# A change to a kernel

A Trainium2 kernel in raw Bass. Each change is traced through the code before it is run; then its result is given, and at the end why.

## The inputs

From the reference program:

~~~python
D_MODEL = 1024
BATCH = 1
SEQ = 256
DEPTH = 2
DEC_BATCH = 8
DEC_SEQ = 4
PAST_LEN = 2048
PAGE_SIZE = 128
MLA_HEADS = 8
Q_LORA = 384
KV_LORA = 256
NOPE_DIM = 64
ROPE_DIM = 32
V_DIM = 64
ROPE_BASE = 10000.0
Q_BLOCK = 128
SSM_HEADS = 8
SSM_HEAD_DIM = 64
SSM_INNER = SSM_HEADS * SSM_HEAD_DIM
SSM_GROUPS = 2
SSM_STATE = 128
SSM_CONV = 4
SSM_CONV_DIM = SSM_INNER + 2 * SSM_GROUPS * SSM_STATE
SSD_CHUNK = 128
MIX_AB_IN = Q_LORA + KV_LORA + ROPE_DIM + SSM_INNER + SSM_CONV_DIM + SSM_HEADS
MIX_AB_OUT = MLA_HEADS * V_DIM + SSM_INNER
CONF_CH = D_MODEL
CONF_K = 31
N_EXPERTS = 16
N_GROUPS = 4
TOP_K = 2
D_EXPERT = 256
DN_ALPHA = (2 * DEPTH) ** 0.25
DN_BETA = (8 * DEPTH) ** -0.25
EPS = 1e-6
kernel_name = 'hybrid_mla_ssd_conformer_moe_step'
~~~

The reference program's inputs, by name, type and shape:

~~~text
x_prompt: float32 [1, 256, 1024]
x_sample: float32 [8, 4, 1024]
cache_ckv: float32 [1, 160, 128, 256]
cache_kpe: float32 [1, 160, 128, 32]
state_ssm: float32 [1, 8, 8, 64, 128]
state_ssm_conv: float32 [1, 8, 3, 1024]
state_conf_conv: float32 [1, 8, 30, 1024]
page_table: int32 [8, 16]
w_in_ab: float32 [1, 1024, 2216]
g_q_norm: float32 [1, 384]
g_kv_norm: float32 [1, 256]
w_uq: float32 [1, 384, 8, 96]
w_uk: float32 [1, 256, 8, 64]
w_uv: float32 [1, 256, 8, 64]
ssm_conv_w: float32 [1, 4, 1024]
ssm_conv_b: float32 [1, 1024]
ssm_dt_bias: float32 [1, 8]
ssm_a_log: float32 [1, 8]
ssm_d: float32 [1, 8]
ssm_norm_g: float32 [1, 512]
w_out_ab: float32 [1, 1024, 1024]
conf_w_in: float32 [1, 1024, 2048]
conf_b_in: float32 [1, 2048]
conf_dw_w: float32 [1, 31, 1024]
conf_dw_b: float32 [1, 1024]
conf_norm_g: float32 [1, 1024]
conf_norm_b: float32 [1, 1024]
conf_w_out: float32 [1, 1024, 1024]
conf_b_out: float32 [1, 1024]
ln_mix_g: float32 [2, 1024]
ln_mix_b: float32 [2, 1024]
ln_ffn_g: float32 [2, 1024]
ln_ffn_b: float32 [2, 1024]
w_router: float32 [1024, 16]
router_bias: float32 [16]
moe_w_gate: float32 [2, 16, 1024, 256]
moe_w_up: float32 [2, 16, 1024, 256]
moe_w_down: float32 [2, 16, 256, 1024]
~~~

## The kernel

This version passes the check below. Parts that the changes do not touch are left out, as marked.

~~~python
from contextlib import ExitStack
import numpy as np
import concourse.bass as bass
from concourse import mybir
F32 = mybir.dt.float32
I32 = mybir.dt.int32
ALU = mybir.AluOpType
ACT = mybir.ActivationFunctionType
AX = mybir.AxisListType.X
P = 128
D = 1024
KC = D // P
SEQ = 256
NB, NS = 8, 4
T = SEQ + NB * NS
TILES = ((0, 128), (128, 128), (256, 32))
H = 8
QL, R, E_PE, VD = 384, 256, 32, 64
NSTATE = 128
NP = 16
NEG = -1.0e30
# ... lines 22 to 24 left out
NE = 16
CAP = 64
MAX_EXTRA = 8
SLOT_ROWS = (NE + MAX_EXTRA) * CAP
NOBODY = 1 << 20
KW = 31
HIST = KW - 1
# ... lines 32 to 38 stand in the diff
        cols[name] = (at, at + w)
        at += w
    return cols, at
CONST, NCONST = const_layout()
def constants():
    c = np.zeros((P, NCONST), np.float32)
    i = np.arange(P)
    def put(name, value):
        a, b = CONST[name]
        value = np.asarray(value, np.float32)
        c[:value.shape[0], a:b] = value.reshape(value.shape[0], b - a)
# ... lines 50 to 56 left out
    same = (k[:, None] // NS) == (k[None, :] // NS)
# ... lines 58 to 63 left out
    for g in range(2):
        ok = ((k[None, :] // NS) == (4 * g + row_b[:, None])) & ((k[None, :] % NS) <= row_s[:, None])
        new[:, g] = np.where(ok, 0.0, NEG)
    put("mask_new", new)
# ... lines 68 to 70 left out
    inv = np.float32(10000.0) ** (-np.arange(16, dtype=np.float32) / np.float32(16))
    ang = pos.astype(np.float32)[:, :, None] * inv[None, None, :]
# ... lines 73 to 80 stand in the diff
    put("eps", np.full((P, 1), EPS))
    put("item_thr", np.broadcast_to(np.tile(np.arange(1, 5) * CAP, NE), (P, 64)))
    put("item_k", np.broadcast_to(np.arange(MAX_EXTRA), (P, MAX_EXTRA)))
    return c
def param_layout():
    widths = [("g_q", 3), ("conv_w", 32), ("conv_b", 8), ("g_y", 4), ("d_skip", 4), ("dt_bias", 8),
              ("a_log", 8), ("b_in", 16), ("dw_w", 8 * KW), ("dw_b", 8), ("gn", 8), ("bn", 8),
# ... lines 88 to 94 left out
class Chain:
    def __init__(self, engine, sem):
        self.engine, self.sem, self.count = engine, sem, 0
    def step(self, instruction):
        self.count += 1
        instruction.then_inc(self.sem, 1)
        self.engine.wait_ge(self.sem, self.count)
def hybrid_trunk(nc, a, o):
    ctx = ExitStack()
    with ctx:
        def sb(name, cols, dt=F32):
            return ctx.enter_context(nc.sbuf_tensor(name, [P, cols], dt))
        def sem(name):
            return ctx.enter_context(nc.semaphore(name))
        ps = [ctx.enter_context(nc.psum_tensor(f"bank{i}", [P, 512], F32)) for i in range(8)]
        X = sb("x_tok", 3 * D)[:].rearrange("p (t d) -> p t d", t=3)
# ... lines 111 to 115 left out
        slot_t = sb("slots", 3 * 6144)
        M = sb("mixer", 24472)
        small = sb("small", 640)
        ints = sb("ints", 64, I32)
        def cst(name, rows=P):
            lo, hi = CONST[name]
            return C[0:rows, lo:hi]
        def prm(name):
            lo, hi = PARAM[name]
            return PM[:, lo:hi]
# ... lines 126 to 132 left out
        ident, ones = cst("ident"), cst("ones")
# ... lines 134 to 170 left out
        S = at(M, 0, 2080)
# ... lines 172 to 186 left out
        ld_const, ld_x, ld_xT, ld_wtok, ld_wq, ld_hist = map(sem, (
            "ld_const", "ld_x", "ld_xT", "ld_wtok", "ld_wq", "ld_hist"))
        ld_h0, ld_wout, ld_rows = map(sem, ("ld_h0", "ld_wout", "ld_rows"))
        ring_ld = [sem(f"ring_ld{i}") for i in range(4)]
        zeroed, tok_mm, tok_kept, piece_mm, hq_kept, ch_kept = map(sem, (
            "zeroed", "tok_mm", "tok_kept", "piece_mm", "hq_kept", "ch_kept"))
        sq_ready, sum_mm, std_ready, hq_ready, kv_ready, kvT_mm, kvT_kept = map(sem, (
            "sq_ready", "sum_mm", "std_ready", "hq_ready", "kv_ready", "kvT_mm", "kvT_kept"))
        conv_ready, xb_ready, dt_z, dt_ln, dtA_ready = map(sem, (
            "conv_ready", "xb_ready", "dt_z", "dt_ln", "dtA_ready"))
        acs_kept, row_mm, seg_ready, decay_ready, e_ready = map(sem, (
            "acs_kept", "row_mm", "seg_ready", "decay_ready", "e_ready"))
        xs_mm, dx_ready, bt_mm, bt_kept, bm_ready, cb_mm, m_ready = map(sem, (
            "xs_mm", "dx_ready", "bt_mm", "bt_kept", "bm_ready", "cb_mm", "m_ready"))
        ydiag_mm, state_mm, h1_ready, yoff_mm, h2_ready, sstate_mm, sstate_kept = map(sem, (
            "ydiag_mm", "state_mm", "h1_ready", "yoff_mm", "h2_ready", "sstate_mm", "sstate_kept"))
        y_gated, y_ready = map(sem, ("y_gated", "y_ready"))
        stored = sem("stored")
        dve_step, act_step, pool_step = map(sem, ("dve_step", "act_step", "pool_step"))
        n_stored = [0]
        eps = cst("eps")
        qn_mm, q_kept, kvT_act, qa_mm, qa_act, qa_dve, qpT_mm, qpT_kept = map(sem, (
            "qn_mm", "q_kept", "kvT_act", "qa_mm", "qa_act", "qa_dve", "qpT_mm", "qpT_kept"))
        pscore_mm, pmax_ready, pexp_ready, prob_ready, probT_mm, probT_kept, po_mm, po_kept = map(sem, (
            "pscore_mm", "pmax_ready", "pexp_ready", "prob_ready", "probT_mm", "probT_kept", "po_mm",
            "po_kept"))
        s_mm, s_kept, s_new, s_max, s_exp, sT_mm, sT_kept, so_mm, so_kept, soT_mm, soT_kept = map(sem, (
            "s_mm", "s_kept", "s_new", "s_max", "s_exp", "sT_mm", "sT_kept", "so_mm", "so_kept", "soT_mm", "soT_kept"))
        slot_ld = [sem(f"slot_ld{n}") for n in range(6)]
        kv_ld = ring_ld + slot_ld[0:4]
        v_used, omla_mm, cat_kept, h2_stored, h0_stored, ckv_stored, conv_stored, ld_pages = map(sem, (
# ... lines 218 to 254 left out
        def products_attention(pe):
# ... lines 256 to 289 left out
            def prompt_scores(h):
# ... lines 291 to 293 left out
                for lo, q0, n in ((0, 0, P), (P, P, SEQ)):
# ... lines 295 to 297 left out
                    nc.tensor.matmul(b[:, lo + n - P:lo + n], ident, cst("mask_q"), start=False, stop=False,
                                     skip_group_check=True)
# ... lines 300 to 345 left out
            for g in range(2):
# ... lines 347 to 386 left out
                for m, c in enumerate(V_ORDER[g]):
                    for pg in range(2):
                        for j in range(4):
                            mm = nc.tensor.matmul(ps[4][32 * j:32 * j + 32, 0:R], PT[:, 2 * c + pg, 32 * j:32 * j + 32],
                                                  PAGES[c][:, j, pg, 0:R], start=(m == 0 and pg == 0), stop=False,
                                                  skip_group_check=True)
# ... lines 393 to 488 left out
        def dve_attention(dve, steps):
# ... lines 490 to 535 left out
            for g in range(2):
# ... lines 537 to 546 left out
                V.scalar_tensor_tensor(S[:, 2048:2080], ps[6][:, 0:32], SCALE,
                                       cst("mask_new")[:, 32 * g:32 * g + 32], ALU.mult, ALU.add).then_inc(s_new, 1)
# ... lines 549 to 560 left out
        out_mm, res_kept, ln_var, ln_std, ln_done, xt_mm, xt_kept = map(sem, (
            "out_mm", "res_kept", "ln_var", "ln_std", "ln_done", "xt_mm", "xt_kept"))
        x1_stored = sem("x1_stored")
        ln_norm = sem("ln_norm")
# ... lines 565 to 574 stand in the diff
        def ln_dve(dve, steps, s, t, nt):
            V = nc.vector
            st = LNS[0:nt, 20 * t:20 * t + 12].rearrange("p (a b) -> p a b", a=2)
            mv, rs = LNS[0:nt, 20 * t + 12:20 * t + 14], LNS[0:nt, 20 * t + 14:20 * t + 15]
            x = X[0:nt, t, :]
            for n in range(2):
                op = V.bn_stats(st[:, n, :], X[0:nt, t, n * 512:(n + 1) * 512])
# ... lines 582 to 594 left out
        def ln_act(act, s, t):
            nt = TILES[t][1]
            act.wait_ge(ln_var, 3 * s + t + 1)
            nc.scalar.activation(LNS[0:nt, 20 * t + 14:20 * t + 15], LNS[0:nt, 20 * t + 13:20 * t + 14], ACT.Sqrt,
                                 bias=cst("eps", nt)).then_inc(ln_std, 1)
        def ln_pool(pool, s, dst=None, done=None):
            G = nc.gpsimd
            pool.wait_ge(ld_rows, 32 * (s + 1))
            for t, (t0, nt) in enumerate(TILES):
                if t < 2:
                    pool.wait_ge(ln_norm, 3 * s + t + 1)
                    G.tensor_tensor(X[0:nt, t, :], X[0:nt, t, :], ROWS[0:nt, 0, :], ALU.mult).then_inc(pool_step, 1)
                    pool.wait_ge(pool_step, 2 * s + t + 1)
                    G.tensor_tensor(X[0:nt, t, :], X[0:nt, t, :], ROWS[0:nt, 1, :], ALU.add).then_inc(ln_done, 1)
                if dst is not None:
                    ln_finished(pool, s, t)
                    pool.dma_start(dst[t0:t0 + nt], X[0:nt, t, :]).then_inc(done, 16)
# ... lines 612 to 632 left out
        RT = M[:, 7936:9216]
        XG = at(M, 9216, 2, D)
        GY = at(M, 12184, 3, 2, D)
        XGT = at(xT_t, 0, 2, KC, 2 * CAP)
        yd = nc.dram_tensor("expert_rows", (SLOT_ROWS, D), F32).ap()
        xd = [nc.dram_tensor(f"x_rows{l}", (T, D), F32).ap() for l in range(2)]
        slots = [nc.dram_tensor(f"slot_tokens{l}", (SLOT_ROWS, 1), I32).ap() for l in range(2)]
        TID, DI = ints[:, 0:3], ints[:, 3:9]
        IDX, IDXX = ints[:, 9:17], ints[0:CAP, 17:17 + MAX_EXTRA]
        XE, XN = ints[:, 25:25 + MAX_EXTRA], ints[:, 33:35]
        tables_ready = sem("tables_ready")
        logit_mm, logit_exp, pick_ready, rank_mm, dest_ready, tok_scattered, xg_zero = map(sem, (
# ... lines 645 to 653 stand in the diff
                       "hs_ready": ("act", 3, 1), "ht_kept": ("act", 3, 2), "ys_kept": ("act", 3, 3),
                       "xgt_kept": ("dve", 2, 1), "hh_ready": ("dve", 2, 2)}
        def wait_extra(eng, l, step, i):
            who, n, k = EXTRA_STEPS[step]
            eng.wait_ge(EX[l][who], i * n + k)
# ... lines 659 to 665 left out
            return w_slot(15) if u else w_slot(5)
        def weights(w):
# ... lines 668 to 674 stand in the diff
                with eng.If(n_extra > 1):
                    body(1, 1)
                    with eng.Fori(1, MAX_EXTRA // 2) as q:
                        for u in range(2):
                            with eng.If(q * 2 + u < n_extra):
# ... lines 680 to 682 left out
        def loads_moe(sp, l):
# ... lines 684 to 710 left out
            for n in range(NW, NE):
                sp.wait_ge(y_mm, 16 * l + n - NW + 1)
                load(l, n)
            def body(i, u):
                e = sp.value_load(XE[0:1, bass.ds(i, 1)], min_val=0, max_val=NE - 1)
                sp.wait_ge(y_mm, 16 * l + (16 if u else 12))
# ... lines 717 to 731 left out
        def down(pe, w, b):
            _, wd = weights(w)
            for h in range(2):
                for n in range(2):
                    mm = nc.tensor.matmul(ps[6 + b][64 * n:64 * n + 64, :], HT[:, b, h * 64:h * 64 + 64],
                                          wd[:, h, n * 512:(n + 1) * 512], start=(h == 0), stop=(h == 1),
                                          skip_group_check=True)
            return mm
        def router_products(pe, l, t):
# ... lines 741 to 743 left out
            wr = prm("w_router").rearrange("p (k e) -> p k e", k=KC)
# ... lines 745 to 747 left out
            if t == 2:
                mm.then_inc(logit_mm, 1)
# ... lines 750 to 763 stand in the diff
                if N:
                    pe.wait_ge(xgt_kept, N // 2)
                gathered_transposes(pe, xb).then_inc(xT_mm, 1)
            def second_half(n):
                N, b = 16 * l + n, n % 2
                pe.wait_ge(hh_ready, N + 1)
                if N >= 2:
                    pe.wait_ge(ht_kept, N - 1)
                nc.tensor.transpose(ps[4 + b][:, 0:P], HH[:, b, :], ident).then_inc(ht_mm, 1)
                pe.wait_ge(ht_kept, N + 1)
                if N >= 2:
                    pe.wait_ge(ys_kept, N - 1)
                down(pe, w_slot(n), b).then_inc(y_mm, 1)
            transposes(0)
            for n in range(NE):
                N = 16 * l + n
                pe.wait_ge(w_ld[n % NW], w_loaded(l, n))
                pe.wait_ge(xgt_kept, N // 2 + 1)
                if N >= 2:
                    pe.wait_ge(hh_ready, N - 1)
                gate_up(pe, w_slot(n), n // 2 % 2, n % 2).then_inc(gu_mm, 1)
# ... lines 785 to 789 left out
            pe.wait_ge(ys_kept, 16 * (l + 1))
            def extra(i, u):
# ... lines 792 to 795 left out
                wait_extra(pe, l, "xgt_kept", i)
                gate_up(pe, x_slot(u), 0, 0).then_inc(x["pe"], 1)
                wait_extra(pe, l, "hh_ready", i)
                nc.tensor.transpose(ps[4][:, 0:P], HH[:, 0, :], ident).then_inc(x["pe"], 1)
                wait_extra(pe, l, "ht_kept", i)
                down(pe, x_slot(u), 0).then_inc(x["pe"], 1)
            each_extra(pe, l, extra)
        def act_moe(act, steps, l):
# ... lines 804 to 818 left out
            def second_half(n):
                N, b = 16 * l + n, n % 2
                act.wait_ge(ht_mm, N + 1)
                if N >= 2:
                    act.wait_ge(y_mm, N - 1)
                keep_ht(b).then_inc(ht_kept, 1)
                act.wait_ge(y_mm, N + 1)
                if N >= 2:
                    act.wait_ge(ystore[b], N // 2 * 32)
                keep_y(b, b).then_inc(ys_kept, 1)
                act.wait_ge(ys_kept, N + 1)
                store_y(n * CAP, b, ystore[b])
            act.wait_ge(tok_scattered, 96 * (l + 1))
            act.dma_start(IDX, slots[l][0:NE * CAP].rearrange("(n p) o -> p (n o)", p=P),
                          allow_slow_non_contiguous=True).then_inc(idx_ld, 16)
            act.dma_start(IDXX, slots[l][NE * CAP:].rearrange("(n p) o -> p (n o)", p=CAP),
                          allow_slow_non_contiguous=True).then_inc(idx_ld, 16)
            for n in range(NE):
                N = 16 * l + n
                act.wait_ge(gu_mm, N + 1)
                if N >= 2:
                    act.wait_ge(hh_ready, N - 1)
                silu(n % 2).then_inc(hs_ready, 1)
# ... lines 842 to 844 left out
            def extra(i, u):
                x = EX[l]
                wait_extra(act, l, "gu_mm", i)
                silu(0).then_inc(x["act"], 1)
                wait_extra(act, l, "ht_mm", i)
                keep_ht(0).then_inc(x["act"], 1)
                wait_extra(act, l, "y_mm", i)
# ... lines 852 to 854 left out
                wait_extra(act, l, "ys_kept", i)
                store_y(i * CAP + NE * CAP, u, x[f"ystore{u}"])
            act.wait_ge(ystore[0], 256 * (l + 1))
            act.wait_ge(ystore[1], 256 * (l + 1))
            each_extra(act, l, extra)
        def dve_moe(dve, steps, l):
# ... lines 861 to 873 stand in the diff
            dve.wait_ge(logit_exp, l + 1)
# ... lines 875 to 914 stand in the diff
            V.tensor_tensor(three[:, 4, :], three[:, 1, :], three[:, 3, :], ALU.mult)
            V.tensor_tensor(three[:, 5, :], three[:, 2, :], three[:, 3, :], ALU.mult)
            dve.wait_ge(rank_mm, l + 1)
            FL = RT[:, 600:664].rearrange("p (e j) -> p e j", e=NE)
            EXT, CUM, BASE = RT[:, 664:680], RT[:, 680:696], RT[:, 696:712]
            steps.step(V.tensor_tensor(FL, ps[7][:, 48:64].unsqueeze(2).to_broadcast([P, NE, 4]),
                                       cst("item_thr").rearrange("p (e j) -> p e j", e=NE), ALU.is_gt))
# ... lines 922 to 946 stand in the diff
                op = V.tensor_scalar(X[0:nt, t, :], X[0:nt, t, :], ALPHA, None, ALU.mult)
            steps.step(op)
# ... lines 949 to 954 left out
            def keep(n):
                N = 16 * l + n
                dve.wait_ge(xT_mm, N // 2 + 1)
                if N >= 4:
                    dve.wait_ge(gu_mm, N - 2)
                keep_xgt(n // 2 % 2).then_inc(xgt_kept, 1)
            keep(0)
            for n in range(NE):
# ... lines 963 to 965 left out
                dve.wait_ge(hs_ready, N + 1)
                if N >= 2:
                    dve.wait_ge(ht_mm, N - 1)
                gate(n % 2).then_inc(hh_ready, 1)
            def extra(i, u):
                x = EX[l]
                wait_extra(dve, l, "xT_mm", i)
                keep_xgt(0).then_inc(x["dve"], 1)
                wait_extra(dve, l, "hs_ready", i)
# ... lines 975 to 997 stand in the diff
                        ap=DI[0:nt, 2 * t + k:2 * t + k + 1], axis=0), in_=TID[0:nt, t:t + 1], in_offset=None
                        ).then_inc(tok_scattered, 16)
            pool.wait_ge(tok_scattered, 96 * (l + 1))
            pool.wait_ge(idx_ld, 32 * (l + 1))
            pool.wait_ge(x1_stored, 48 * (l + 1))
            def gather(b, rows, idx, done):
                pool.indirect_dma_start(out=XG[0:rows, b, :], out_offset=None, in_=xd[l],
                                        in_offset=bass.IndirectOffsetOnAxis(ap=idx, axis=0),
                                        bounds_check=T - 1, oob_is_err=False).then_inc(done, 16)
            for n in range(NE // 2):
# ... lines 1008 to 1013 stand in the diff
                with pool.If(n_extra > i):
                    if i:
                        pool.wait_ge(x["gat"], 16 * i)
                    if i < 2:
                        pool.wait_ge(xT_mm, 8 * l + 7 + i)
# ... lines 1019 to 1026 left out
            pool.wait_ge(ystore[1], 256 * (l + 1))
            for t, (t0, nt) in enumerate(TILES):
# ... lines 1029 to 1035 stand in the diff
                pe.wait_ge(ld_wout, 16)
# ... lines 1037 to 1046 stand in the diff
            router_products(pe, l, 1)
            router_products(pe, l, 2)
# ... lines 1049 to 1056 left out
        def dve_layer_out(dve, steps, l):
# ... lines 1058 to 1062 left out
            for t, (t0, nt) in enumerate(TILES):
                dve.wait_ge(out_mm, 3 * l + t + 1)
                for n in range(2):
                    xv = X[0:nt, t, n * 512:(n + 1) * 512]
# ... lines 1067 to 1069 left out
                if l:
                    steps.step(V.tensor_tensor(X[0:nt, t, :], X[0:nt, t, :], BOUT[0:nt], ALU.add))
# ... lines 1072 to 1081 stand in the diff
                ln_pool(pool, 1)
            else:
                ln_pool(pool, 3, o["y"], stored)
                n_stored[0] += 3
        CWO = at(M, 0, KC, D)
        VP = at(M, 8192, KC, HIST + SEQ)
# ... lines 1088 to 1094 stand in the diff
        MU, RC = M[:, 22528:22816], M[:, 22816:23104]
        BOUT = M[:, 23104:24128]
        SG = at(M, 17264, 2, T)
        diag_ready, tap_mm, prod_ready = sem("diag_ready"), sem("tap_mm"), sem("prod_ready")
# ... lines 1099 to 1105 stand in the diff
                    sp.wait_ge(zeroed, 3)
                    sp.dma_start(VS[:, :, 0:HIST, :], a["conf_hist"]).then_inc(ld_hist, 16)
# ... lines 1108 to 1116 left out
        def products_conformer(pe):
# ... lines 1118 to 1129 left out
            for k in range(KC):
                pe.wait_ge(diag_ready, k + 1)
                for j in range(PE_TAPS):
                    tap = KW - PE_TAPS + j
                    mm = nc.tensor.matmul(ps[4 + k // 2][:, k % 2 * SEQ:(k % 2 + 1) * SEQ], DIAG[:, k % 2, j, :],
# ... lines 1135 to 1146 stand in the diff
        def act_conformer(act, steps):
            bi = prm("b_in")
            dw = prm("dw_w").rearrange("p (c k) -> p c k", k=KW)
            def diagonals(k):
                for j in range(PE_TAPS):
                    tap = KW - PE_TAPS + j
# ... lines 1153 to 1162 left out
            for k in range(KC):
                if k >= 2:
# ... lines 1165 to 1176 stand in the diff
            V = nc.vector
            bi = prm("b_in")
            dw = prm("dw_w").rearrange("p (c k) -> p c k", k=KW)
            dve.wait_ge(zeroed, 3)
            dve.wait_ge(ld_hist, 32)
            def glu(k):
                dve.wait_ge(sig_ready, k + 1)
                b = ps[(2 * k) % 8]
                V.scalar_tensor_tensor(VP[:, k, HIST:], b[:, 0:SEQ], bi[:, k:k + 1], SG[:, k % 2, 0:SEQ], ALU.add, ALU.mult)
# ... lines 1186 to 1191 stand in the diff
                    return V.tensor_scalar(cp, VP[:, k, 0:SEQ], dw[:, k, 0:1], prm("dw_b")[:, k:k + 1], ALU.mult, ALU.add)
                return V.scalar_tensor_tensor(cp, VP[:, k, j:j + SEQ], dw[:, k, j:j + 1], cp, ALU.mult, ALU.add)
            glu(0)
            glu(1)
            for k in range(0, KC, 2):
                dve.wait_ge(v_ready, k + 2)
                for j in range(KW - PE_TAPS):
                    for c in (k, k + 1):
                        if j:
                            dve.wait_ge(dve_step, steps.count - 1)
                        steps.count += 1
# ... lines 1203 to 1228 stand in the diff
            G.memset(VP[:, :, 0:HIST], 0.0).then_inc(zeroed, 1)
            pool.wait_ge(ld_hist, 32)
            pool.wait_ge(glu_mm, 16)
            pool.wait_ge(v_ready, 8)
# ... lines 1233 to 1239 stand in the diff
                op.then_inc(prod_ready, 1)
            store(o["cconv_p"], VP[:, :, SEQ:SEQ + HIST], conv_stored)
# ... lines 1242 to 1244 left out
        def _(sp):
# ... lines 1246 to 1251 left out
            sp.wait_ge(zeroed, 1)
# ... lines 1253 to 1257 left out
            for t, (t0, nt) in enumerate(TILES):
                sp.dma_start(X[0:nt, t, :], a["x"][t0:t0 + nt]).then_inc(ld_x, 16)
# ... lines 1260 to 1265 left out
        def _(pe):
# ... lines 1267 to 1273 left out
            def latents():
                pe.wait_ge(sq_ready, 6)
# ... lines 1276 to 1311 left out
            for h in range(H):
# ... lines 1313 to 1318 left out
                nc.tensor.matmul(ps[h % 4][:, SEQ:T], DTA[0:32, 2, h:h + 1].to_broadcast([32, P]),
                                 cst("tri_s", 32), start=True, stop=True).then_inc(row_mm, 1)
# ... lines 1321 to 1368 left out
            pe.wait_ge(sq_ready, 7)
# ... lines 1370 to 1388 left out
        def _(act):
            steps = Chain(act, act_step)
            act.wait_ge(ld_const, 32)
            act.wait_ge(zeroed, 1)
            for t, (t0, nt) in enumerate(TILES):
                act.wait_ge(tok_kept, 3)
                op = nc.scalar.activation(T1[0:nt, t, 0:R], TK[0:nt, t, 0:R], ACT.Square, accum_out=SS[0:nt, t:t + 1])
                op.then_inc(sq_ready, 1)
            for k in range(3):
                act.wait_ge(hq_kept, k + 1)
                nc.scalar.activation(SQ[:, k, :], HQ[:, k, :], ACT.Square).then_inc(sq_ready, 1)
            act.wait_ge(sq_ready, 3)
# ... lines 1401 to 1437 left out
            nc.scalar.activation(SQ, Y, ACT.Square).then_inc(sq_ready, 1)
# ... lines 1439 to 1447 left out
        def _(dve):
            steps = Chain(dve, dve_step)
            V = nc.vector
            dve.wait_ge(zeroed, 1)
# ... lines 1452 to 1481 left out
            V.tensor_tensor(DTAM[0:32], DTA[0:32, 2, :].unsqueeze(1).to_broadcast([32, NB, 8]),
                            cst("bmask", 32).unsqueeze(2).to_broadcast([32, NB, 8]), ALU.mult).then_inc(dtA_ready, 1)
# ... lines 1484 to 1513 left out
            V.tensor_tensor(TOE[0:32, 16:24], ACS[0:32, 104:112], ACS[0:32, 96:104], ALU.subtract).then_inc(acs_kept, 1)
            for h in range(H):
# ... lines 1516 to 1519 left out
                V.scalar_tensor_tensor(L[0:32, h, SEQ:T], ps[h % 4][0:32, SEQ:T], ACS[0:32, 96 + h:97 + h],
                                       cst("mask_ssd_s", 32), ALU.subtract, ALU.add).then_inc(seg_ready, 1)
# ... lines 1522 to 1574 left out
        def _(pool):
# ... lines 1576 to 1580 left out
            G.memset(TK[:, 2, :], 0.0).then_inc(zeroed, 1)
            pool.dma_start(pages[0:1, :], a["pages"]).then_inc(ld_pages, 16)
            def store(dst, src, done=None):
                if done is None:
                    n_stored[0] += 1
                pool.dma_start(dst, src).then_inc(stored if done is None else done, 16)
# ... lines 1587 to 1591 left out
            store(o["kpe_s"], KPE[0:32, 2, :])
            pool.wait_ge(ch_kept, 12)
# ... lines 1594 to 1599 stand in the diff
            pool.wait_ge(yoff_mm, 1)
            pool.wait_ge(decay_ready, 1)
            h0v = H0.rearrange("p b (h d) -> p (b h) d", d=64)
            G.tensor_tensor(h0v, h0v, DEC[:, 16:80].unsqueeze(2).to_broadcast([P, 64, 64]), ALU.mult).then_inc(bm_ready, 1)
# ... lines 1604 to 1694 left out
~~~

## The check

Each version is built for the chip and then run in the instruction-level simulator with its race detector on. The run must end, and the outputs must be finite and agree with the reference within bounds. A version can fail by a data race, a semaphore race, a deadlock, NaN or inf, wrong values, a read of memory that it has not written, or a refusal by the build. The simulator fills memory that was never written with NaN and refuses most reads of bytes that still belong to an earlier tile.

## Change 1, to the kernel above

~~~diff
--- before.py
+++ after.py
@@ -32,7 +32,7 @@
 def const_layout():
     widths = [("ident", P), ("ones", P), ("tri", P), ("tri_strict", P), ("mask_ssd", P), ("mask_q", P),
               ("tri_s", 32), ("blk_s", 32), ("mask_ssd_s", 32), ("bmask", NB), ("mask_new", 64),
-              ("cos", 48), ("sin", 48), ("row_of", NE), ("prio16", NE), ("prio4", 4), ("valid", 3),
+              ("cos", 48), ("sin", 48), ("row_of", NE), ("base_of", NE), ("earlier", 16), ("later", 16), ("valid", 3),
               ("eps", 1), ("item_thr", 64), ("item_k", MAX_EXTRA)]
     at, cols = 0, {}
     for name, w in widths:
@@ -73,8 +73,10 @@
     put("cos", np.cos(ang))
     put("sin", np.sin(ang))
     put("row_of", np.broadcast_to(np.arange(NE) * CAP, (P, NE)))
-    put("prio16", np.broadcast_to(NE - np.arange(NE), (P, NE)))
-    put("prio4", np.broadcast_to(4 - np.arange(4), (P, 4)))
+    put("base_of", np.broadcast_to((NE - 1) * CAP - np.arange(NE) * CAP, (P, NE)))
+    four = np.arange(4)
+    put("earlier", np.broadcast_to((four[None, :] < four[:, None]).reshape(-1), (P, 16)))
+    put("later", np.broadcast_to((four[None, :] >= four[:, None]).reshape(-1), (P, 16)))
     valid = np.ones((P, 3))
     valid[32:, 2] = 0
     put("valid", valid)
@@ -565,10 +567,12 @@
         LNS = small[:, 512:572]
         def ln_finished(eng, s, t):
             eng.wait_ge(*((ln_norm, 3 * s + 3) if t == 2 else (ln_done, 2 * s + t + 1)))
-        def out_projection(pe, l, lhs, w, t):
+        def out_projection(pe, l, lhs, w, t, ready=None):
             t0, nt = TILES[t]
             for n in range(2):
                 for k in range(KC):
+                    if ready is not None and n == 0:
+                        pe.wait_ge(ready, k + 1)
                     mm = nc.tensor.matmul(ps[2 * t + n][0:nt, :], lhs[:, k, t0:t0 + nt],
                                           w[:, k, n * 512:(n + 1) * 512], start=(k == 0), stop=(k == KC - 1))
             mm.then_inc(out_mm, 1)
@@ -645,9 +649,9 @@
             "logit_mm", "logit_exp", "pick_ready", "rank_mm", "dest_ready", "tok_scattered", "xg_zero"))
         w_ld = slot_ld
         gat, ystore = [sem("gat0"), sem("gat1")], [sem("ystore0"), sem("ystore1")]
-        idx_ld, xT_mm, xgt_kept, gu_mm, hs_ready, hh_ready, ht_mm, ht_kept, y_mm, ys_kept, gy_ld = map(sem, (
-            "idx_ld", "xT_mm", "xgt_kept", "gu_mm", "hs_ready", "hh_ready", "ht_mm", "ht_kept", "y_mm", "ys_kept",
-            "gy_ld"))
+        gy_t = [sem(f"gy_t{t}") for t in range(3)]
+        idx_ld, xT_mm, xgt_kept, gu_mm, hs_ready, hh_ready, ht_mm, ht_kept, y_mm, ys_kept = map(sem, (
+            "idx_ld", "xT_mm", "xgt_kept", "gu_mm", "hs_ready", "hh_ready", "ht_mm", "ht_kept", "y_mm", "ys_kept"))
         EX = [{k: sem(f"extra{l}_{k}") for k in ("w_ld0", "w_ld1", "gat", "pe", "act", "dve", "ystore0", "ystore1")}
               for l in range(2)]
         EXTRA_STEPS = {"xT_mm": ("pe", 4, 1), "gu_mm": ("pe", 4, 2), "ht_mm": ("pe", 4, 3), "y_mm": ("pe", 4, 4),
@@ -668,7 +672,7 @@
             return (w[:, 0:4096].rearrange("p (k h f) -> p k h f", k=KC, h=2),
                     w[:, 4096:6144].rearrange("p (h d) -> p h d", h=2))
         def each_extra(eng, l, body):
-            eng.wait_ge(dest_ready, l + 1)
+            eng.wait_ge(dest_ready, 2 * l + 2)
             n_extra = eng.value_load(XN[0:1, l:l + 1], min_val=0, max_val=MAX_EXTRA)
             with eng.If(n_extra > 0):
                 body(0, 0)
@@ -750,14 +754,16 @@
         def products_moe(pe, l):
             pe.wait_ge(pick_ready, l + 1)
             picks = RT[:, 0:48].rearrange("p (t e) -> p t e", t=3)
-            for t in range(3):
-                for u in range(t + 1):
-                    nc.tensor.matmul(ps[7][:, t * NE:(t + 1) * NE], cst("tri_strict") if u == t else ones,
-                                     picks[:, u, :], start=(u == 0), stop=(u == t))
+            nc.tensor.matmul(ps[7][:, 0:NE], cst("tri_strict"), picks[:, 0, :], start=True, stop=True,
+                             skip_group_check=True)
             for u in range(3):
-                mm = nc.tensor.matmul(ps[7][:, 48:64], ones, picks[:, u, :], start=(u == 0), stop=(u == 2))
+                nc.tensor.matmul(ps[7][:, (u + 1) * NE:64].rearrange("p (t e) -> p t e", e=NE), ones,
+                                 picks[:, u, :].unsqueeze(1).to_broadcast([P, 3 - u, NE]), start=(u == 0), stop=False,
+                                 skip_group_check=True)
+            mm = nc.tensor.matmul(ps[7][:, NE:48], cst("tri_strict"), RT[:, NE:48], start=False, stop=True,
+                                  skip_group_check=True)
             mm.then_inc(rank_mm, 1)
-            pe.wait_ge(dest_ready, l + 1)
+            pe.wait_ge(dest_ready, 2 * l + 2)
             def transposes(n):
                 N, xb = 16 * l + n, n // 2 % 2
                 pe.wait_ge(gat[xb], 16 * (N // 4 + 1))
@@ -861,13 +867,25 @@
             V = nc.vector
             t3 = lambda off, n=NE: RT[:, off:off + 3 * n].rearrange("p (t e) -> p t e", t=3)
             M12, EXPL, PR, SEL = t3(0), t3(48), t3(96), t3(144)
-            O1, O2, W16, SM = t3(192), t3(240), t3(288), t3(336)
-            four = RT[:, 384:384 + 8 * 12].rearrange("p (n g) -> p n g", n=8)
+            O1, O2, W16, PLACE = t3(192), t3(240), t3(288), t3(336)
+            G12, GPLACE, GSUM = RT[:, 384:396], RT[:, 396:408], RT[:, 408:420]
             three = RT[:, 480:480 + 8 * 3].rearrange("p (n t) -> p n t", n=8)
-            G12 = RT[:, 504:516].rearrange("p (t g) -> p t g", t=3)
             RK_ = t3(520)
             D12 = RT[:, 568:574].rearrange("p (t k) -> p t k", t=3)
-            big = lambda x: x.unsqueeze(2)
+            W32 = RT[:, 424:472].rearrange("p (t e) -> p t e", t=3)
+            four = lambda v: v.rearrange("p t (g m) -> p (t g) m", m=4)
+            def places(v, out, n):
+                gt, ge = (RT[:, 840 + 192 * i:840 + 192 * i + 16 * n].rearrange("p (g a b) -> p g a b", a=4, b=4)
+                          for i in range(2))
+                this, other = v.unsqueeze(3).to_broadcast([P, n, 4, 4]), v.unsqueeze(2).to_broadcast([P, n, 4, 4])
+                V.tensor_tensor(gt, other, this, ALU.is_gt)
+                steps.step(V.tensor_tensor(ge, other, this, ALU.is_ge))
+                for x, mask in ((gt, "later"), (ge, "earlier")):
+                    x = x.rearrange("p g a b -> p g (a b)")
+                    op = V.tensor_tensor(x, x, cst(mask).unsqueeze(1).to_broadcast([P, n, 16]), ALU.mult)
+                steps.step(op)
+                steps.step(V.tensor_tensor(gt, gt, ge, ALU.add))
+                steps.step(V.tensor_reduce(out, gt.rearrange("p g a b -> p (g a) b"), AX, ALU.add))
             if l:
                 dve.wait_ge(conv_stored, 64)
             V.memset(EXPL, 0.0).then_inc(xg_zero, 1)
@@ -875,40 +893,21 @@
             steps.step(V.tensor_scalar(PR, EXPL, 1.0, None, ALU.add))
             steps.step(V.reciprocal(PR, PR))
             steps.step(V.tensor_tensor(SEL, PR, prm("r_bias").unsqueeze(1).to_broadcast([P, 3, NE]), ALU.add))
-            s4 = SEL.rearrange("p t (g m) -> p (t g) m", m=4)
-            V.tensor_tensor(four[:, 0, :], s4[:, :, 0], s4[:, :, 1], ALU.max)
-            V.tensor_tensor(four[:, 1, :], s4[:, :, 0], s4[:, :, 1], ALU.min)
-            V.tensor_tensor(four[:, 2, :], s4[:, :, 2], s4[:, :, 3], ALU.max)
-            steps.step(V.tensor_tensor(four[:, 3, :], s4[:, :, 2], s4[:, :, 3], ALU.min))
-            V.tensor_tensor(four[:, 4, :], four[:, 0, :], four[:, 2, :], ALU.max)
-            V.tensor_tensor(four[:, 5, :], four[:, 0, :], four[:, 2, :], ALU.min)
-            steps.step(V.tensor_tensor(four[:, 6, :], four[:, 1, :], four[:, 3, :], ALU.max))
-            steps.step(V.tensor_tensor(four[:, 5, :], four[:, 5, :], four[:, 6, :], ALU.max))
-            steps.step(V.tensor_tensor(four[:, 7, :], four[:, 4, :], four[:, 5, :], ALU.add))
-            def first_largest(values, out, prio, n, tmp, tmp3):
-                steps.step(V.tensor_reduce(tmp3, values, AX, ALU.max))
-                steps.step(V.tensor_tensor(tmp, values, big(tmp3).to_broadcast([P, 3, n]), ALU.is_equal))
-                steps.step(V.tensor_tensor(tmp, tmp, prio.unsqueeze(1).to_broadcast([P, 3, n]), ALU.mult))
-                steps.step(V.tensor_reduce(tmp3, tmp, AX, ALU.max))
-                steps.step(V.tensor_tensor(out, tmp, big(tmp3).to_broadcast([P, 3, n]), ALU.is_equal))
-            grp = four[:, 7, :].rearrange("p (t g) -> p t g", t=3)
-            tmp4 = four[:, 0, :].rearrange("p (t g) -> p t g", t=3)
-            first_largest(grp, G12, cst("prio4"), 4, tmp4, three[:, 0, :])
-            gflat = G12.rearrange("p t g -> p (t g)")
-            steps.step(V.tensor_scalar(four[:, 1, :], gflat, 1.0, -NEG, ALU.subtract, ALU.mult))
-            smv = SM.rearrange("p t (g m) -> p (t g) m", m=4)
-            steps.step(V.tensor_tensor(smv, s4, gflat.unsqueeze(2).to_broadcast([P, 12, 4]), ALU.mult))
-            steps.step(V.tensor_tensor(smv, smv, four[:, 1, :].unsqueeze(2).to_broadcast([P, 12, 4]), ALU.add))
-            first_largest(SM, O1, cst("prio16"), NE, W16, three[:, 0, :])
-            steps.step(V.scalar_tensor_tensor(SM, O1, 2 * NEG, SM, ALU.mult, ALU.add))
-            first_largest(SM, O2, cst("prio16"), NE, W16, three[:, 0, :])
-            valid = cst("valid").unsqueeze(2).to_broadcast([P, 3, NE])
-            V.tensor_tensor(O1, O1, valid, ALU.mult)
-            steps.step(V.tensor_tensor(O2, O2, valid, ALU.mult))
-            V.tensor_tensor(M12, O1, O2, ALU.add).then_inc(pick_ready, 1)
-            for k, o_ in enumerate((O1, O2)):
-                steps.step(V.tensor_tensor(W16, PR, o_, ALU.mult))
-                steps.step(V.tensor_reduce(three[:, 1 + k, :], W16, AX, ALU.add))
+            places(four(SEL), PLACE.rearrange("p t e -> p (t e)"), 12)
+            steps.step(V.scalar_tensor_tensor(W16, PLACE, 2.0, SEL, ALU.is_lt, ALU.mult))
+            steps.step(V.tensor_reduce(GSUM, four(W16), AX, ALU.add))
+            places(GSUM.rearrange("p (t g) -> p t g", t=3), GPLACE, 3)
+            steps.step(V.scalar_tensor_tensor(G12.rearrange("p (t g) -> p t g", t=3),
+                                              GPLACE.rearrange("p (t g) -> p t g", t=3), 0.0,
+                                              cst("valid").unsqueeze(2).to_broadcast([P, 3, 4]), ALU.is_equal, ALU.mult))
+            chosen = G12.unsqueeze(2).to_broadcast([P, 12, 4])
+            V.scalar_tensor_tensor(four(M12), four(PLACE), 2.0, chosen, ALU.is_lt, ALU.mult).then_inc(pick_ready, 1)
+            V.scalar_tensor_tensor(four(O1), four(PLACE), 0.0, chosen, ALU.is_equal, ALU.mult)
+            steps.step(V.scalar_tensor_tensor(four(O2), four(PLACE), 1.0, chosen, ALU.is_equal, ALU.mult))
+            V.tensor_tensor(W16, PR, O1, ALU.mult)
+            steps.step(V.tensor_tensor(W32, PR, O2, ALU.mult))
+            V.tensor_reduce(three[:, 1, :], W16, AX, ALU.add)
+            steps.step(V.tensor_reduce(three[:, 2, :], W32, AX, ALU.add))
             steps.step(V.tensor_tensor(three[:, 3, :], three[:, 1, :], three[:, 2, :], ALU.add))
             steps.step(V.tensor_scalar(three[:, 3, :], three[:, 3, :], 1e-30, None, ALU.max))
             steps.step(V.reciprocal(three[:, 3, :], three[:, 3, :]))
@@ -922,25 +921,25 @@
             steps.step(V.tensor_reduce(EXT, FL, AX, ALU.add))
             steps.step(V.tensor_tensor_scan(CUM, EXT, EXT, 0.0, ALU.add, ALU.bypass))
             V.tensor_copy(XN[0:1, l:l + 1], CUM[0:1, 15:16])
+            rank = ps[7][:, 0:48].rearrange("p (t e) -> p t e", t=3)
+            V.tensor_tensor(RK_, rank, cst("row_of").unsqueeze(1).to_broadcast([P, 3, NE]), ALU.add)
             steps.step(V.tensor_tensor(BASE, CUM, EXT, ALU.subtract))
-            steps.step(V.tensor_scalar(BASE, BASE, float(CAP), float((NE - 1) * CAP), ALU.mult, ALU.add))
-            steps.step(V.tensor_tensor(BASE, BASE, cst("row_of"), ALU.subtract))
-            rank = ps[7][:, 0:48].rearrange("p (t e) -> p t e", t=3)
+            steps.step(V.scalar_tensor_tensor(BASE, BASE, float(CAP), cst("base_of"), ALU.mult, ALU.add))
             steps.step(V.scalar_tensor_tensor(W16, rank, float(CAP), BASE.unsqueeze(1).to_broadcast([P, 3, NE]),
                                               ALU.is_ge, ALU.mult))
-            steps.step(V.tensor_tensor(W16, W16, cst("row_of").unsqueeze(1).to_broadcast([P, 3, NE]), ALU.add))
-            steps.step(V.tensor_tensor(RK_, rank, W16, ALU.add))
-            for k, o_ in enumerate((O1, O2)):
-                steps.step(V.tensor_tensor(W16, RK_, o_, ALU.mult))
-                steps.step(V.tensor_reduce(D12[:, :, k], W16, AX, ALU.add))
-            steps.step(V.tensor_copy(DI.rearrange("p (t k) -> p t k", t=3), D12))
+            steps.step(V.tensor_tensor(RK_, RK_, W16, ALU.add))
+            V.tensor_tensor(W16, RK_, O1, ALU.mult)
+            steps.step(V.tensor_tensor(W32, RK_, O2, ALU.mult))
+            V.tensor_reduce(D12[:, :, 0], W16, AX, ALU.add)
+            steps.step(V.tensor_reduce(D12[:, :, 1], W32, AX, ALU.add))
+            V.tensor_copy(DI.rearrange("p (t k) -> p t k", t=3), D12).then_inc(dest_ready, 1)
             ended = RT[0:1, 712:712 + MAX_EXTRA * NE].rearrange("p (i e) -> p i e", i=MAX_EXTRA)
             out8 = RT[0:1, 1264:1272]
             steps.step(V.tensor_tensor(ended, CUM[0:1].unsqueeze(1).to_broadcast([1, MAX_EXTRA, NE]),
                                        cst("item_k", 1).unsqueeze(2).to_broadcast([1, MAX_EXTRA, NE]), ALU.is_le))
             steps.step(V.tensor_reduce(out8, ended, AX, ALU.add))
             V.tensor_copy(XE[0:1], out8).then_inc(dest_ready, 1)
-            dve.wait_ge(dest_ready, l + 1)
+            dve.wait_ge(dest_ready, 2 * l + 2)
             for t, (t0, nt) in enumerate(TILES):
                 dve.wait_ge(x1_stored, 48 * (l + 1))
                 dve.wait_ge(xt_kept, 6 * l + 3)
@@ -975,23 +974,31 @@
                 gate(0).then_inc(x["dve"], 1)
             each_extra(dve, l, extra)
             for t, (t0, nt) in enumerate(TILES):
-                dve.wait_ge(gy_ld, 96 * (l + 1))
+                dve.wait_ge(gy_t[t], 32 * (l + 1))
                 for k in range(2):
                     op = V.scalar_tensor_tensor(X[0:nt, t, :], GY[0:nt, t, k, :], three[0:nt, 4 + k, t:t + 1], X[0:nt, t, :],
                                                 ALU.mult, ALU.add)
                     steps.step(op)
                 ln_dve(dve, steps, 2 * l + 1, t, nt)
+        ZERO_ROWS = P - 32
+        CLEARS = range(NE * CAP, SLOT_ROWS, ZERO_ROWS)
+        N_TABLES = 3 + len(CLEARS)
+        def fill_tables(pool):
+            for n in range(2):
+                pool.dma_start(slots[n], a["nobody"]).then_inc(tables_ready, 16)
+            pool.dma_start(TID, a["token_ids"]).then_inc(tables_ready, 16)
+            pool.wait_ge(zeroed, 1)
+            for row in CLEARS:
+                n = min(ZERO_ROWS, SLOT_ROWS - row)
+                pool.dma_start(yd[row:row + n], X[32:32 + n, 2, :]).then_inc(tables_ready, 16)
         def pool_moe(pool, l):
             G = nc.gpsimd
             pool.wait_ge(out_mm, 3 * (l + 1))
             if l == 0:
                 G.memset(XG, 0.0).then_inc(zeroed, 1)
-                pool.wait_ge(zeroed, 2)
-                for n in range(4):
-                    pool.dma_start(yd[NE * CAP + n * P:NE * CAP + (n + 1) * P], XG[:, n % 2, :]).then_inc(tables_ready, 16)
-                pool.wait_ge(tables_ready, 112)
-            pool.wait_ge(tables_ready, 112)
-            pool.wait_ge(dest_ready, l + 1)
+            pool.wait_ge(zeroed, 2)
+            pool.wait_ge(tables_ready, 16 * N_TABLES)
+            pool.wait_ge(dest_ready, 2 * l + 1)
             for t, (t0, nt) in enumerate(TILES):
                 for k in range(2):
                     pool.indirect_dma_start(out=slots[l], out_offset=bass.IndirectOffsetOnAxis(
@@ -1008,6 +1015,7 @@
                 if n >= 2:
                     pool.wait_ge(xT_mm, 8 * l + n - 1)
                 gather(n % 2, P, IDX[:, n:n + 1], gat[n % 2])
+            pool.wait_ge(dest_ready, 2 * l + 2)
             n_extra = pool.value_load(XN[0:1, l:l + 1], min_val=0, max_val=MAX_EXTRA)
             x = EX[l]
             def extras_from(i):
@@ -1029,7 +1037,7 @@
                 for k in range(2):
                     pool.indirect_dma_start(out=GY[0:nt, t, k, :], out_offset=None, in_=yd,
                                             in_offset=bass.IndirectOffsetOnAxis(
-                                                ap=DI[0:nt, 2 * t + k:2 * t + k + 1], axis=0)).then_inc(gy_ld, 16)
+                                                ap=DI[0:nt, 2 * t + k:2 * t + k + 1], axis=0)).then_inc(gy_t[t], 16)
         def products_layer_out(pe, l):
             if l == 0:
                 pe.wait_ge(cat_kept, 4)
@@ -1037,10 +1045,9 @@
                 pe.wait_ge(y_ready, 1)
                 lhs, w = CAT, WOUT
             else:
-                pe.wait_ge(cn_ready, 8)
                 pe.wait_ge(ld_wout, 48)
                 lhs, w = CV, CWO
-            out_projection(pe, l, lhs, w, 0)
+            out_projection(pe, l, lhs, w, 0, cn_ready if l else None)
             out_projection(pe, l, lhs, w, 1)
             router_products(pe, l, 0)
             out_projection(pe, l, lhs, w, 2)
@@ -1072,10 +1079,6 @@
                 ln_dve(dve, steps, 2 * l, t, nt)
             dve_moe(dve, steps, l)
         def pool_layer_out(pool, store, l):
-            if l == 0:
-                for n in range(2):
-                    pool.dma_start(slots[n], a["nobody"]).then_inc(tables_ready, 16)
-                pool.dma_start(TID, a["token_ids"]).then_inc(tables_ready, 16)
             ln_pool(pool, 2 * l, xd[l], x1_stored)
             pool_moe(pool, l)
             if l == 0:
@@ -1088,7 +1091,7 @@
         VS = at(M, 10480, KC, HIST + NS, NB)
         CV = at(M, 12656, KC, T)
         CQ = at(M, 14960, KC, T)
-        PE_TAPS = 9
+        PE_TAPS = 7
         DIAG = at(M, 14960, 2, PE_TAPS, P)
         PROD = at(M, 18432, 4, NB, NS, KW)
         CW = at(M, 18432, 4, KC, P)
@@ -1099,7 +1102,8 @@
         glu_mm, sig_ready, v_ready, dw_ready, mean_kept, cn_ready = map(sem, (
             "glu_mm", "sig_ready", "v_ready", "dw_ready", "mean_kept", "cn_ready"))
         def loads_conformer(sp):
-            sp.wait_ge(gy_ld, 96)
+            for t in range(3):
+                sp.wait_ge(gy_t[t], 32)
             for n in range(16):
                 if n == 4:
                     sp.wait_ge(ln_norm, 6)
@@ -1135,12 +1139,12 @@
                                           VP[:, k, tap:tap + SEQ], start=(j == 0), stop=(j == PE_TAPS - 1),
                                           skip_group_check=True)
                 mm.then_inc(tap_mm, 1)
-            pe.wait_ge(dw_ready, 2 * KC + 1)
             for k in range(KC):
+                pe.wait_ge(dw_ready, KC + 2 + k)
                 mm = nc.tensor.matmul(ps[0][:, 0:T], ones, CV[:, k, :], start=(k == 0), stop=(k == KC - 1))
             mm.then_inc(sum_mm, 1)
-            pe.wait_ge(sq_ready, 8)
             for k in range(KC):
+                pe.wait_ge(sq_ready, 8 + k // 2)
                 mm = nc.tensor.matmul(ps[1][:, 0:T], ones, CQ[:, k, :], start=(k == 0), stop=(k == KC - 1))
             mm.then_inc(sum_mm, 1)
             pe.wait_ge(std_ready, 4)
@@ -1165,12 +1169,13 @@
                     act.wait_ge(tap_mm, k - 1)
                 diagonals(k)
             act.wait_ge(tap_mm, KC)
-            act.wait_ge(mean_kept, 1)
-            nc.scalar.activation(CQ, CV, ACT.Square).then_inc(sq_ready, 1)
+            for q in range(KC // 2):
+                act.wait_ge(mean_kept, q + 1)
+                nc.scalar.activation(CQ[:, 2 * q:2 * q + 2], CV[:, 2 * q:2 * q + 2], ACT.Square).then_inc(sq_ready, 1)
             act.wait_ge(sum_mm, 4)
             nc.scalar.activation(RC, ps[1][:, 0:T], ACT.Sqrt, bias=eps, scale=1.0 / D).then_inc(std_ready, 1)
-            act.wait_ge(mean_kept, 2)
             for k in range(8):
+                act.wait_ge(mean_kept, KC // 2 + k // 2 + 1)
                 nc.scalar.activation(CV[:, k, :], CV[:, k, :], ACT.Silu, bias=prm("bn")[:, k:k + 1],
                                      scale=prm("gn")[:, k:k + 1]).then_inc(cn_ready, 1)
         def dve_conformer(dve, steps):
@@ -1186,6 +1191,10 @@
                 V.scalar_tensor_tensor(VS[:, k, HIST:, :], b[:, SEQ:T].rearrange("p (b s) -> p s b", s=NS), bi[:, k:k + 1],
                                        SG[:, k % 2, SEQ:T].rearrange("p (b s) -> p s b", s=NS), ALU.add, ALU.mult
                                        ).then_inc(v_ready, 1)
+            def sample_sum(k):
+                dve.wait_ge(prod_ready, k + 1)
+                V.tensor_reduce(CV[:, k, SEQ:T], PROD[:, k % 4].rearrange("p b s j -> p (b s) j"), AX, ALU.add
+                                ).then_inc(dw_ready, 1)
             def tap(k, j):
                 cp = CV[:, k, 0:SEQ]
                 if j == 0:
@@ -1203,26 +1212,32 @@
                         tap(c, j).then_inc(dve_step, 1)
                     if j in (5, 14) and k + 2 < KC:
                         glu(k + 2 + (j == 14))
+                    if k + 2 == KC and j in (10, 13, 16, 19):
+                        sample_sum((j - 10) // 3)
+            for k in range(4, KC):
+                sample_sum(k)
+            dve.wait_ge(dw_ready, KC)
+            V.tensor_tensor(CV[:, :, SEQ:T], CV[:, :, SEQ:T], prm("dw_b").unsqueeze(2).to_broadcast([P, KC, T - SEQ]),
+                            ALU.add).then_inc(dw_ready, 1)
             dve.wait_ge(dve_step, steps.count)
             for k in range(KC):
                 dve.wait_ge(tap_mm, 2 * (k // 2) + 2)
                 cp = CV[:, k, 0:SEQ]
                 V.tensor_tensor(cp, cp, ps[4 + k // 2][:, k % 2 * SEQ:(k % 2 + 1) * SEQ], ALU.add).then_inc(dw_ready, 1)
-            for k in range(KC):
-                dve.wait_ge(prod_ready, k + 1)
-                V.tensor_reduce(CV[:, k, SEQ:T], PROD[:, k % 4].rearrange("p b s j -> p (b s) j"), AX, ALU.add
-                                ).then_inc(dw_ready, 1)
-            dve.wait_ge(dw_ready, 2 * KC)
-            V.tensor_tensor(CV[:, :, SEQ:T], CV[:, :, SEQ:T], prm("dw_b").unsqueeze(2).to_broadcast([P, KC, T - SEQ]),
-                            ALU.add).then_inc(dw_ready, 1)
-            dve.wait_ge(dw_ready, 2 * KC + 1)
             dve.wait_ge(sum_mm, 3)
             steps.step(V.tensor_scalar(MU, ps[0][:, 0:T], 1.0 / D, None, ALU.mult))
-            V.tensor_tensor(CV, CV, MU.unsqueeze(1).to_broadcast([P, KC, T]), ALU.subtract).then_inc(mean_kept, 1)
+            dve.wait_ge(dw_ready, 2 * KC + 1)
+            pair = lambda q: CV[:, 2 * q:2 * q + 2]
+            for q in range(KC // 2):
+                V.tensor_tensor(pair(q), pair(q), MU.unsqueeze(1).to_broadcast([P, 2, T]), ALU.subtract
+                                ).then_inc(mean_kept, 1)
             dve.wait_ge(std_ready, 4)
             steps.step(V.reciprocal(RC, RC))
-            dve.wait_ge(mean_kept, 1)
-            V.tensor_tensor(CV, CV, RC.unsqueeze(1).to_broadcast([P, KC, T]), ALU.mult).then_inc(mean_kept, 1)
+            dve.wait_ge(mean_kept, KC // 2)
+            dve.wait_ge(sq_ready, 11)
+            for q in range(KC // 2):
+                V.tensor_tensor(pair(q), pair(q), RC.unsqueeze(1).to_broadcast([P, 2, T]), ALU.mult
+                                ).then_inc(mean_kept, 1)
         def pool_conformer(pool, store):
             G = nc.gpsimd
             pool.wait_ge(ln_norm, 6)
@@ -1233,7 +1248,7 @@
             dw = prm("dw_w").rearrange("p (c k) -> p c k", k=KW)
             for k in range(KC):
                 if k >= 4:
-                    pool.wait_ge(dw_ready, KC + k - 3)
+                    pool.wait_ge(dw_ready, k - 3)
                 for s in range(NS):
                     op = G.tensor_tensor(PROD[:, k % 4, :, s, :], VS[:, k, s:s + KW, :].rearrange("p j b -> p b j"),
                                          dw[:, k, :].unsqueeze(1).to_broadcast([P, NB, KW]), ALU.mult)
@@ -1594,6 +1609,7 @@
             pool.wait_ge(ld_hist, 16)
             store(o["sconv_p"], XP[:, :, SEQ:SEQ + 3], conv_stored)
             store(o["sconv_s"], XS[:, :, :, 4:7], conv_stored)
+            fill_tables(pool)
             pool.wait_ge(bt_kept, 3)
             G.tensor_tensor(BM[0:32], BTOK[0:32, 2, :].unsqueeze(1).to_broadcast([32, NB, 256]),
                             cst("bmask", 32).unsqueeze(2).to_broadcast([32, NB, 256]), ALU.mult).then_inc(bm_ready, 1)
~~~

### Trace

1. Hunks in order.
- Constants: `prio16`, `prio4` become `base_of`, `earlier`, `later`.
- `out_projection`: optional per-k wait on `cn_ready`.
- Semaphores: `gy_ld` becomes `gy_t[0..2]`.
- `dest_ready`: two increments per layer; waits `2*l+1` and `2*l+2`.
- `products_moe`: five fp32 matmuls into ps[7].
- `dve_moe`: ranking by `places`, scratch RT 840:1224, new G12, GPLACE, GSUM, W32; slot arithmetic reordered.
- `fill_tables`: slots, TID and zeroing of yd move into the first pool phase; source is X tile 2 rows 32 up.
- Conformer: PE_TAPS 7, sample sums moved, `dw_ready` renumbered, normalisation by pairs, `mean_kept` and `sq_ready` recounted.

2. Constants. Widths 16+16+16 replace 16+4, so C grows 28 columns, 112 bytes per partition. `earlier` at [a,b] is b<a, `later` is b>=a; both flatten to 16. `base_of` is 960-64e, the old two-step value. The total is not printable; growth is small.

3. `places`, n=12. `gt` is 840:1032, `ge` 1032:1224; `ended` ends at 840 and `out8` starts at 1264. Each operand has three free dims, which fits three 3-D patterns. gt[a,b] is v[b]>v[a]. Is the tie rule the old first-largest? `gt` keeps b>=a, `ge` keeps b<a: an equal earlier value beats, self contributes 0. Places are 0..3 without duplicates. The masked pair precedes a step, then the add, then the reduce to [P,48], each stepped. The unstepped member of each pair is followed by a stepped one on the same in-order engine, whose increment is waited for. For n=3, 48 columns per scratch suffice, and GSUM was stepped.

4. Selection. Group score was largest plus second; now the sum of `PLACE < 2` times SEL, the same two terms plus zeros. G12 is GPLACE==0 times valid, so padded rows pick nothing. O1 and O2 are places 0 and 1 of the chosen group, M12 their union. RT layout: G12 384:396, GPLACE to 408, GSUM to 420, W32 424:472, `three` from 480, RK_ 520:568, D12 568:574. No overlap. M12's increment is its own completion, and PE reads only M12.

5. ps[7]. First matmul: columns 0:16, strict times p0. u=0 with start=True writes 16:64 with p0 three times. Does that start damage 0:16? The Trainium skill's PSUM page says `first_mm` clears bits, not data, and nothing adds to 0:16 afterwards. u=1 adds p1 to 32:64, u=2 adds p2 to 48:64; the last adds strict times p1 and p2 to 16:48 where bits are set. Tile 1 = ones p0 + strict p1; tile 2 = ones (p0+p1) + strict p2; totals = all three. Shapes [P,3-u,16] match on both sides. `stop=False` on 48:64 has no effect on the data, and `rank_mm` sits on the last matmul, which completes last. Values right.

6. Slot arithmetic. RK_ = rank + row_of; W16 = (rank>=64)*BASE; sum equals the old destination. The unstepped RK_ write precedes three stepped operations before its next use. W16 and W32 hold separate products, so dropping steps between them is harmless. PE's later `down` into ps[7] lies behind `dest_ready` 2l+2, after all rank reads.

7. `dest_ready`. Layer 0: DI copy gives 1, XE copy 2; layer 1: 3 and 4. Both come from DVE in order. Pool waits 1 or 3 before the scatter, which reads DI only; it waits 2 or 4 before `value_load(XN...)`. `each_extra` uses 2 or 4. Could DI of layer 1 overwrite a gather still reading it? DVE waited for all three `gy_t` at 32 at the end of layer 0. Closed.

8. `fill_tables`. CLEARS is 1024,1120,...,1504: five times 96 rows plus 32 = 512. N_TABLES = 3+6 = 9, wait 144, the full sum. Old 112 was 3+4. Source rows 32:128 of X tile 2: who writes them? Printed loads and layer norm write only 0:32 there. The zeroing must lie before `G.memset(TK[:, 2, :], 0.0).then_inc(zeroed, 1)`, in lines left out. `sp.wait_ge(zeroed, 1)` ahead of the X loads is consistent with it, and the new `pool.wait_ge(zeroed, 1)` orders against it. This remains the unseen point. Later writes to yd's extra rows are ordered through `tables_ready`, the scatter and `tok_scattered`. XG's memset is still waited for at `zeroed` 2 before gathers; layer 1 meets it already.

9. `gy_t`. Two gathers per tile, wait 32(l+1); the DVE loop needs only that tile's GY. `loads_conformer` waits all three.

10. RT 840:1224 is M 8776:9160. In layer 1 that is VP, which ends at 10480. Are VP's readers done? DVE waits `conv_stored` 64 before the memset; PE's taps precede `out_mm`. In layer 0 the mixer's occupants there are in lines left out.

11. Conformer taps. DIAG is 2*7*128=1792, ending at 16752, below SG at 17264. DVE does taps 0..23, PE 24..30. For k=6, j=10,13,16,19 call sums 0..3. Does the pool cycle? Its k=0..3 need only `v_ready` 8, given by glu(7) at k=4, j=14. Pool k=4 waits `dw_ready` 1, k=7 waits 4; sums 4..7 follow the loop, so no cycle. PROD slot k%4 is reused only after that sum's increment.

12. `dw_ready`: sums 1..8, bias 9, tap adds 10..17. PE waits 10+k, so both halves of CV[k] are written. It writes ps[0] while DVE reads ps[4..7]: different banks, and glu's ps[0] reads are finished.

13. Pairs. MU waits `sum_mm` 3, after PE read all CV. `mean_kept` 1..4; squares raise `sq_ready` 8..11; PE waits 8+k//2: 8 for k=0, 11 for k=7. CQ overwrites DIAG only after `tap_mm` 8. The multiplies wait `sq_ready` 11, closing the square-versus-scale hazard, and raise 5..8; Silu k waits 5+k//2. PE's n=0 waits k+1 up to 8, so n=1 and tile 1 are covered. `cn_ready` 1 implies MU has left ps[0]; `std_ready` 4 freed ps[1].

14. No fault follows from printed lines. The riskiest new access is the DMA from X[32:,2], ordered by `pool.wait_ge(zeroed, 1)`; a failure there would be an unwritten read. Next is the layer 0 scratch. The forecast is a pass.

Verdict before the run: it passes the check (chance of passing: 81 in 100).

### Result

The version passed the check.

## Why change 1 passed

A near version failed with a data race:

~~~text
RaceCondition: Single-core race (core 0)
WRITE(slot_tokens0) without proper synchronization with prior op WRITE(slot_tokens0) that updates tok_scattered to 32, but this WRITE only waited on tok_scattered >= 0. Both are SDMA packets (numbered per (queue, engine) ring, over the whole run, in the order their producers registered them): prior is packet #24 on SWDGE queue 0 (qPoolDynamic) engine 0; current is packet #25 on SWDGE queue 0 (qPoolDynamic) engine 0: same ring (engine 0), but no packet from #24 up to (not including) #25 carries DMB or WB, and a bit on the later packet itself orders nothing before it. Remedy: DMB or WB on the ea [cut]
[cut]
~~~

From that version to this one:

~~~diff
--- before.py
+++ after.py
@@ -755,10 +755,10 @@
             pe.wait_ge(pick_ready, l + 1)
             picks = RT[:, 0:48].rearrange("p (t e) -> p t e", t=3)
+            nc.tensor.matmul(ps[7][:, 0:NE], cst("tri_strict"), picks[:, 0, :], start=True, stop=True,
+                             skip_group_check=True)
             for u in range(3):
                 nc.tensor.matmul(ps[7][:, (u + 1) * NE:64].rearrange("p (t e) -> p t e", e=NE), ones,
                                  picks[:, u, :].unsqueeze(1).to_broadcast([P, 3 - u, NE]), start=(u == 0), stop=False,
                                  skip_group_check=True)
-            nc.tensor.matmul(ps[7][:, 0:NE], cst("tri_strict"), picks[:, 0, :], start=True, stop=True,
-                             skip_group_check=True)
             mm = nc.tensor.matmul(ps[7][:, NE:48], cst("tri_strict"), RT[:, NE:48], start=False, stop=True,
                                   skip_group_check=True)
~~~

The easiest place to break is the order of the two starting matmuls in ps[7]. By the Trainium skill's PSUM page, a starting matmul clears the `has_written` bits of the whole 2 KiB bank on the quadrants that it writes. It clears bits, not data.

Here the matmul into `ps[7][:, 0:NE]` comes first. The `u == 0` matmul clears the bank again, which is harmless because nothing adds to columns 0:16 later. It also sets the bits of 16:64. The matmuls for `u` = 1 and 2 add, and the last one, `start=False` into `ps[7][:, NE:48]`, adds onto set bits.

The near version issued the 0:16 matmul after the loop. Its `start=True` cleared the bits of 16:48, so the last matmul overwrote the sums of earlier tiles. The ranks of tiles 1 and 2 then restarted from zero, and their tokens got slots that earlier tiles already held.

The scatters into `slots[l]` are not ordered among themselves and rely on distinct rows. The message shows this: a WRITE of `slot_tokens0` against the one that takes `tok_scattered` to 32, with no wait between. The prior is the second tile 0 scatter in issue order; the later one is likely from tile 1, since the message names no tile. Moving that matmul is the only difference.

The trace in hindsight. The forecast was right. Step 5 decided it: it ran the five matmuls in order, found that the second start spares the data of 0:16, and found the bits of 16:48 set when the last matmul adds.

Step 7 has a slip: the scatter "reads DI only". It also reads `in_=TID[0:nt, t:t + 1]`, loaded in `fill_tables` and covered by `pool.wait_ge(tables_ready, 16 * N_TABLES)`, which is 144.

Step 14 ranks the DMA from X rows 32 up as riskiest; the near run points to the bank clear.

Steps 8 and 10 rested on left-out lines. The pass settles for the simulator that those X rows were written and that the layer 0 scratch does no harm there. The chip was not run.

To carry over. When several matmul groups share a PSUM bank on the same quadrants, list the starting matmuls in issue order and check that none comes between a group's start and its last accumulating matmul. Wrong ranks can surface downstream as a write race between scatters that rely on distinct indices.
